# A change to a kernel

A Trainium2 kernel in Tile for eight cores. Each change is traced through the code before it is run; then its result is given, and at the end why.

## The inputs

From the reference program:

~~~python
D_MODEL = 2048
BATCH = 1
SEQ = 512
DEPTH = 1
CHUNK = 64
MIX_WIDTH = D_MODEL
SSM_WIDTH = MIX_WIDTH // 2
POOL_WIDTH = MIX_WIDTH - SSM_WIDTH
SSM_GROUP = 16
SSM_GROUPS = SSM_WIDTH // SSM_GROUP
SSM_STATE = 64
POOL_WINDOWS = (2, 4, 8, 16)
POOL_GROUPS = len(POOL_WINDOWS)
POOL_GROUP = POOL_WIDTH // POOL_GROUPS
D_FF = ((8 * D_MODEL // 3 + 255) // 256) * 256
EPS = 1e-6
DT_MIN = 1e-3
DT_MAX = 1e-1
kernel_name = "hybrid_s5_multiscale_pool_block"
_drawn_inputs = setup_float32
def setup_float32(seed: int = 0) -> dict:
    key = jax.random.key(0)
    ks = jax.random.split(key, 24)
    f32 = jnp.float32
    nrm = lambda k, shape, s: jax.random.normal(k, shape, f32) * s
    gain = lambda k, shape: 1.0 + 0.02 * jax.random.normal(k, shape, f32)
    G, P, H = SSM_GROUPS, SSM_STATE, SSM_GROUP
    lam_im0 = jnp.pi * jnp.arange(P, dtype=f32)
    return {
        "x": jax.random.normal(ks[0], (BATCH, SEQ, D_MODEL), f32),
        "norm_mix": gain(ks[1], (DEPTH, D_MODEL)),
        "w_in": nrm(ks[2], (DEPTH, D_MODEL, MIX_WIDTH), D_MODEL ** -0.5),
        "lambda_re": -0.5 + 0.01 * jax.random.normal(ks[3], (DEPTH, G, P), f32),
        "lambda_im": lam_im0 + 0.01 * jax.random.normal(ks[4], (DEPTH, G, P), f32),
        "log_step": jax.random.uniform(ks[5], (DEPTH, G), f32, math.log(DT_MIN), math.log(DT_MAX)),
        "b_re": nrm(ks[6], (DEPTH, G, P, H), (2.0 * H) ** -0.5),
        "b_im": nrm(ks[7], (DEPTH, G, P, H), (2.0 * H) ** -0.5),
        "c_re": nrm(ks[8], (DEPTH, G, H, P), (2.0 * P) ** -0.5),
        "c_im": nrm(ks[9], (DEPTH, G, H, P), (2.0 * P) ** -0.5),
        "d_skip": nrm(ks[10], (DEPTH, G, H), 1.0),
        "w_glu": nrm(ks[11], (DEPTH, SSM_WIDTH, SSM_WIDTH), SSM_WIDTH ** -0.5),
        "b_glu": nrm(ks[12], (DEPTH, SSM_WIDTH), 0.01),
        "w_pool": nrm(ks[13], (DEPTH, POOL_GROUPS, POOL_GROUP, POOL_GROUP), POOL_GROUP ** -0.5),
        "b_pool": nrm(ks[14], (DEPTH, POOL_GROUPS, POOL_GROUP), 0.01),
        "pool_scale": gain(ks[15], (DEPTH, POOL_WIDTH)),
        "w_out": nrm(ks[16], (DEPTH, MIX_WIDTH, D_MODEL), MIX_WIDTH ** -0.5),
        "norm_ffn": gain(ks[17], (DEPTH, D_MODEL)),
        "w_gate": nrm(ks[18], (DEPTH, D_MODEL, D_FF), D_MODEL ** -0.5),
        "w_up": nrm(ks[19], (DEPTH, D_MODEL, D_FF), D_MODEL ** -0.5),
        "w_down": nrm(ks[20], (DEPTH, D_FF, D_MODEL), D_FF ** -0.5),
        "norm_final": gain(ks[21], (D_MODEL,)),
    }
def setup_float32(seed=0):
    import zlib
    import numpy as np
    out = dict(_drawn_inputs(seed))
    spreads = {}
    factors = {'norm_mix': 4.434,
     'lambda_re': 64.0,
     'lambda_im': 31.0,
     'log_step': 31.904,
     'b_re': 43.608,
     'b_im': 44.04,
     'c_re': 43.84,
     'c_im': 43.552,
     'b_glu': 186.409,
     'b_pool': 8.0,
     'pool_scale': 5.025,
     'norm_ffn': 12.511,
     'norm_final': 21.157}
    for name, (base, spread) in spreads.items():
        noise = np.random.default_rng([zlib.crc32(name.encode()), seed]).standard_normal(out[name].shape)
        drawn = base * np.exp(spread * noise) if base else spread * noise
        out[name] = __import__('jax').numpy.asarray(drawn.astype(out[name].dtype))
    for name, factor in factors.items():
        out[name] = (out[name] * factor).astype(out[name].dtype)
    return out
def setup_inputs():
    return {k: jnp.asarray(v).astype(jnp.bfloat16) for k, v in setup_float32(0).items()}
~~~

## The kernel

This version passes the check below. Parts that the changes do not touch are left out, as marked.

~~~python
from contextlib import ExitStack
import ml_dtypes
import numpy as np
import concourse.bass as bass
from concourse import mybir
F32 = mybir.dt.float32
BF = mybir.dt.bfloat16
ALU = mybir.AluOpType
ACT = mybir.ActivationFunctionType
AX = ("core_a", "core_b", "hbm")
NCH = 64
T = 8
L = 512
D = 2048
DFF = 704
EPS = 1e-6
TWO_PI = 6.283185307179586
C1 = 6.28125
C2 = float(np.float32(0.0019350051879882812))
C3 = TWO_PI - C1 - C2
MAGIC = 12582912.0
def input_shard_spec():
    g = (None, AX)
    return {
        "x": (None, AX, None),
        "w_out": (None, None, AX),
        "w_glu": (None, None, AX),
        "b_glu": g,
        "lambda_re": g + (None,),
        "lambda_im": g + (None,),
        "log_step": g,
        "b_re": g + (None, None),
        "b_im": g + (None, None),
        "c_re": g + (None, None),
        "c_im": g + (None, None),
        "d_skip": g + (None,),
        "norm_ffn": g,
        "w_gate": (None, None, AX),
        "w_up": (None, None, AX),
        "w_down": (None, AX, None),
    }
def _consts():
    p = np.arange(128)
    f = {}
    f["ident"] = np.eye(128)
    f["halves"] = p[:, None] % 64 == p[None, :] % 64
    f["tok"] = p[:, None] % 64 == np.arange(64)[None, :]
    f["mult"] = np.tile(np.concatenate([np.arange(8), 8.0 * np.arange(NCH), np.arange(9)]), (128, 1))
    gp = p // 64
    f["gp"] = np.stack([gp == 0, gp == 1, -1.0 * (gp == 0), -1.0 * (gp == 1)], 1)
    cg = (p // 16) % 2
    f["cg"] = np.stack([cg == 0, cg == 1], 1)
    f["sel"] = p[:, None] % 16 == np.arange(16)[None, :]
    f["zeros"] = np.zeros((128, 32))
    f["bd"] = p[:, None] // 16 == p[None, :] // 16
    f["jsum"] = p[:, None] % 32 == p[None, :] % 32
    off, cols, n = {}, [], 0
    for k, v in f.items():
        off[k] = (n, n + v.shape[1])
        n += v.shape[1]
        cols.append(v.astype(np.float32))
    fc = np.concatenate(cols, 1).astype(ml_dtypes.bfloat16)
    band = np.zeros((8, 128, 176), ml_dtypes.bfloat16)
    for r in range(8):
        w = (2, 4, 8, 16)[r // 2]
        d = np.arange(144)[None, :] - p[:, None]
        full = np.where((d >= 0) & (d < w), 1.0 / w, 0.0) - (d == 0)
        band[r, :, 0:144] = full
        cnt = np.minimum(np.arange(1, 17), w)[None, :]
        first = np.where((d[:, :16] >= 0) & (d[:, :16] < w), 1.0 / cnt, 0.0) - (d[:, :16] == 0)
        hi = first.astype(ml_dtypes.bfloat16)
        band[r, :, 144:160] = hi
        band[r, :, 160:176] = first - hi.astype(np.float64)
    return fc, off, band.reshape(1024, 176)
def kernel(tc, ins, outs):
    nc = tc.nc
    mul, add, sub = ALU.mult, ALU.add, ALU.subtract
    fc_np, off, band_np = _consts()
    fc_d = nc.inline_tensor(fc_np, name="c_bf")
    band_d = nc.inline_tensor(band_np, name="c_band")
    V, G, S, P, TE = nc.vector, nc.gpsimd, nc.sync, nc.scalar, nc.tensor
    pools = {}
    def open_pool(name, kind="sbuf", **kw):
        es = ExitStack()
        p = es.enter_context((tc.sbuf_pool if kind == "sbuf" else tc.psum_pool)(name=name, bufs=1, **kw))
# ... lines 86 to 92 stand in the diff
        pool = "sb" if name in KEEP else "pa" if name in PA else "pb" if name in PB else "pc" if name in PC else "mid" if "ps2" not in pools else "pb"
        return pools[pool].tile(shape, dt, name=name, **kw)
    sb, es_sb = open_pool("sb")
# ... lines 96 to 113 stand in the diff
    P.dma_start(out=nmx[:], in_=ins["norm_mix"][0].rearrange("(k p) -> k p", p=128))
    vec = t("vec", [12, 128], BF)
    ls = t("ls", [4, 2], BF)
# ... lines 117 to 122 stand in the diff
    S.dma_start(out=w_in[:, :, 0, :], in_=wsrc[:, :, bass.ds(pid * 128, 128)])
    S.dma_start(out=fc[:, 320:], in_=fc_d[:, 320:])
    cf = {k: fc[:, a:b] for k, (a, b) in off.items()}
    ident, sel, zeros32 = cf["ident"], cf["sel"], cf["zeros"]
    cn = [t("cnr", [128, 64], BF), t("cni", [128, 64], BF)]
    bn = [t("bnr", [128, 4, 16], BF), t("bni", [128, 4, 16], BF)]
    for i, nm in enumerate(("re", "im")):
        S.dma_start(out=bn[i][:], in_=ins["b_" + nm][0].rearrange("(q g) p h -> (g p) q h", g=2))
    for i, nm in enumerate(("re", "im")):
        S.dma_start(out=cn[i][:], in_=ins["c_" + nm][0].rearrange("g h p -> (g h) p"))
    wv_load = S.dma_start(out=w_in[:, :, 1, :], in_=wsrc[:, :, bass.ds(pid * 128 + 1024, 128)])
    band = t("band", [128, 176], BF)
    S.dma_start(out=band[:], in_=band_d[bass.ds(pid * 128, 128), :])
    vecb = t("vecb", [20, 128], BF)
    S.dma_start(out=vecb[0:8, :], in_=ins["b_pool"][0].rearrange("k (e p) -> (k e) p", p=128))
    S.dma_start(out=vecb[8:16, :], in_=ins["pool_scale"][0].rearrange("(k p) -> k p", p=128))
    S.dma_start(out=vecb[16:18, :], in_=ins["norm_ffn"][0].rearrange("(k p) -> k p", p=128))
    S.dma_start(out=vecb[18:19, :], in_=ins["b_glu"][:, :])
    S.dma_start(out=vecb[19:20, :], in_=ins["d_skip"][0].rearrange("g h -> (g h)").unsqueeze(0))
    wp = t("wp", [128, 8, 256], BF)
    S.dma_start(out=wp[:], in_=ins["w_pool"][0].rearrange("k (e p) d -> p (k e) d", p=128))
    w_out = t("w_out", [128, 16, 256], BF)
    S.dma_start(out=w_out[:, 8:16], in_=ins["w_out"][0, 1024:2048].rearrange("(k p) n -> p k n", p=128))
# ... lines 146 to 153 stand in the diff
        d = S.dma_start(out=out, in_=in_)
# ... lines 155 to 172 stand in the diff
    hT = [[t(f"hT{i}{k}", [128, 8, 256], BF) for k in range(2)] for i in range(2)]
    ho = t("ho", [128, 8, 8, 16], BF)
    st_own, st = t("st_own", [128, 4]), t("st", [128, 8, 4])
    state = {}
    def collective(shared, n):
        es = ExitStack()
        state["cc"] = es.enter_context(tc.collective(replica_groups=[list(range(8))], shared_outs=[x[:] for x in shared], sems=n))
        state["sems"] = list(state["cc"].sems)
        return es
    def send(dst, src, **kw):
        cc, sem = state["cc"], state["sems"].pop(0)
        inc = cc.remote_dma_broadcast_einops(dst, src, remote_sem=sem, **kw)
# ... lines 185 to 195 stand in the diff
    halves = t("halves", [128, 128])
    V.tensor_copy(halves[:], cf["halves"])
# ... lines 198 to 214 stand in the diff
    G.tensor_tensor(r64[:], ms[:], mhalf[:, 0:1], ALU.pow)
    xraw = t("xraw", [128, 16, 64], BF)
    xg = [t(f"xg{i}", [128, 4, 2, 64]) for i in range(2)]
    gmv = gm[:].rearrange("p (h i k) -> p i k h", h=2, i=2)
    def gained(i):
        V.tensor_tensor(xg[i][:], tps[i], gmv[:, i].unsqueeze(3).to_broadcast([128, 4, 2, 64]), mul)
        P.copy(xraw[:].rearrange("p (h i k) t -> p i k h t", h=2, i=2)[:, i], tps[i])
# ... lines 222 to 323 stand in the diff
        for gp in range(2):
            V.tensor_scalar(c2[:, gp], cn[i][:], gpf[:, 4 + gp:5 + gp], None, mul)
        cps = r([128, 128], BF)
        TE.transpose(cps[:], c2[:].rearrange("p g s -> p (g s)"), ident)
# ... lines 328 to 338 stand in the diff
    G.tensor_copy(rho[:], em[:, :, 8:9].unsqueeze(1).to_broadcast([128, 2, 4, NCH]))
    G.memset(rho[:, :, :, 0:1], 0.0)
    def xk(i, kk, h):
        return xT[i][:].rearrange("p R (k h t) -> p R k h t", k=4, h=2)[:, :, kk, h, :]
    order = [(i, kk, h) for i in range(2) for kk in range(4) for h in range(2)]
    u = t("u", [128, 512], BF)
    pu = h2([128, 512])
    for n, (i, kk, h) in enumerate(order):
        TE.matmul(pu[:], w_in[:, 8 * h + 4 * i + kk, 0, :], xk(i, kk, h), start=(n == 0), stop=(n == 15))
    P.copy(u[:], pu[:])
    WT = t("WT", [128, 2, 8, 128], BF)
    for i in range(2):
        wps = r([128, 8, 128], BF)
        for l in range(8):
            TE.transpose(wps[:, l, :], ZM[i][0][:, l].rearrange("p q g h -> p (q g h)"), ident)
        if i:
            P.copy(WT[:, i], wps[:])
        else:
            V.tensor_copy(WT[:, i], wps[:])
    vbp = r([128, 20], BF)
    TE.transpose(vbp[:], vecb[:], ident[0:20, 0:20])
    vB = t("vB", [128, 20])
    V.tensor_copy(vB[:], vbp[:])
    bpool, pscale, gffn, bglu, dsk = vB[:, 0:8], vB[:, 8:16], vB[:, 16:18], vB[:, 18:19], vB[:, 19:20]
    Kb = t("Kb", [128, 8, 128], BF)
    bdb = cf["bd"].unsqueeze(1).to_broadcast([128, 4, 128])
    for hf in range(2):
        kps = r([128, 4, 128])
        for l in range(4):
            for i in range(2):
                TE.matmul(kps[:, l, :], ZM[i][0][:, 4 * hf + l].rearrange("p q g h -> p (q g h)"), CT[i][:], start=(i == 0), stop=(i == 1))
        if hf == 0:
            k0 = t("k0", [128, 128])
            V.tensor_tensor(k0[:], kps[:, 0, :], cf["bd"], mul)
            V.scalar_tensor_tensor(Kb[:, 0, :], ident, dsk, k0[:], mul, add)
# ... lines 374 to 385 stand in the diff
        for R in range(8):
            TE.matmul(pv[64 * (R % 2):64 * (R % 2) + 64, R // 2, :], xk(i, kk, h)[:, R, :], w_in[:, 8 * h + 4 * i + kk, 1, :], start=(n == 0 and R < 2), stop=(n == 15), tile_position=(0, 64 * (R % 2)), skip_group_check=True)
    v_sb = t("v_sb", [128, 4, 128], BF)
    P.copy(v_sb[:], pv[:])
    cc1.close()
    es_pa.close()
    es_pc = open_pool("pc", reuse_waits="tile")[1]
    pl_own, pl = t("pl_own", [128, 512], BF), t("pl", [128, 8, 512], BF)
    g_own = t("g_own", [128, 512], BF)
    gT = [t(f"gT{i}", [128, 8, 256], BF) for i in range(2)]
    y_own = [t(f"y_own{i}", [128, 256], BF) for i in range(2)]
# ... lines 397 to 403 stand in the diff
    t1, t2 = t("t1", [128, 2, 4, NCH]), t("t2", [128, 2, 4, NCH])
    for i in range(2):
        V.tensor_tensor(t1[:, i], bri[:, i], cosc, mul)
        V.tensor_tensor(t2[:, i], bri[:, i], sinc, mul)
    zin = t("zin", [128, 2, 4, NCH])
    V.tensor_tensor(zin[:, 0], t1[:, 0], t2[:, 1], add)
    V.tensor_tensor(zin[:, 1], t1[:, 1], t2[:, 0], sub)
    z = t("z", [128, 2, 4, NCH])
    V.tensor_tensor_scan(z[:].rearrange("p i q c -> p (i q c)"), rho[:].rearrange("p i q c -> p (i q c)"), zin[:].rearrange("p i q c -> p (i q c)"), 0.0, mul, add)
    t3, t4 = t("t3", [128, 2, 4, NCH]), t("t4", [128, 2, 4, NCH])
    V.tensor_tensor(t3[:], z[:], cb, mul)
    V.tensor_tensor(t4[:], z[:], sbb, mul)
# ... lines 416 to 440 stand in the diff
        for ct in range(2):
            for dt_ in range(2):
                TE.matmul(fp[:, ct], wpT[:, k, dt_, 128 * ct:128 * ct + 128], w_out[:, 8 + 2 * k + dt_, :], start=(dt_ == 0 and ct == 0), stop=(dt_ == 1), skip_group_check=True)
        P.copy(wf[:, 2 * k:2 * k + 2], fp[:])
    bs = t("bs", [128, 8], BF)
    G.tensor_tensor(bs[:], bpool, pscale, mul)
    bp = r([128, 512])
    for kt in range(2):
        for k in range(8):
            TE.matmul(bp[:, kt:kt + 1], w_out[:, 8 + k, 128 * kt:128 * kt + 128], bs[:, k:k + 1], start=(k == 0), stop=(k == 7))
    bpo = t("bpo", [128, 2])
    V.tensor_copy(bpo[:], bp[:, 0:2])
    for tt in range(8):
        for i in range(2):
            for q in range(4):
                TE.matmul(yps[32 * q:32 * q + 32, 1:64, tt], ZM[i][1][:, tt, q].rearrange("p g h -> p (g h)"), Sx[i][:, q, 0:63], start=False, stop=(tt == 7 and i == 1), tile_position=(0, 32 * q), skip_group_check=True)
    yf = yps[:].rearrange("p c s -> p (c s)")
    for hf in range(2):
        P.activation(g_own[:, 256 * hf:256 * hf + 256], yf[:, 256 * hf:256 * hf + 256], ACT.Gelu)
        send(gT[hf][:], g_own[:, 256 * hf:256 * hf + 256], repeat=AGP)
    for hf in range(2):
        pg = r([128, 256])
        for k in range(8):
            TE.matmul(pg[:], w_glu[:, k, :], gT[hf][:, k, :], start=(k == 0), stop=(k == 7))
        sg = t(f"sg{hf}", [128, 256])
        P.activation(sg[:], pg[:], ACT.Sigmoid, bias=bglu)
        V.tensor_tensor(y_own[hf][:], sg[:], g_own[:, 256 * hf:256 * hf + 256], mul)
        send(yT[hf][:], y_own[hf][:], repeat=AGP)
    h32 = [t(f"h32{i}", [128, 2, 256]) for i in range(2)]
    sq = t("sq", [128, 2, 512], BF)
    H = [h2([128, 2, 256], name=f"H{hf}") for hf in range(2)]
    for hf in range(2):
        for kt in range(2):
            for k in range(8):
                TE.matmul(H[hf][:, kt], wf[:, k, 128 * kt:128 * kt + 128], pl[:, k, 256 * hf:256 * hf + 256], start=(k == 0 and kt == 0), stop=False, skip_group_check=True)
    for hf in range(2):
        ts_ = slice(256 * hf, 256 * hf + 256)
        for kt in range(2):
# ... lines 479 to 486 stand in the diff
    stp = r([128, 512])
    for a in range(4):
        for kt in range(2):
            TE.matmul(stp[:, a:a + 1], sq[:, kt, 128 * a:128 * a + 128], ones_bf[:], start=(kt == 0), stop=(kt == 1))
    V.tensor_copy(st_own[:], stp[:, 0:4])
    send(st[:], st_own[:], repeat=AGP)
    cc2.close()
    es_ps.close()
    es_pc.close()
# ... lines 496 to 501 stand in the diff
    wload(wd[0:64, 5], ins["w_down"][0, 640:704])
    part = [t(f"part{a}", [128, D], BF) for a in range(4)]
    recv = [t(f"recv{a}", [128, D], BF) for a in range(4)]
    yo = [t(f"yo{a}", [128, 512], BF) for a in range(4)]
    fin = [t(f"fin{a}", [128, 8, 512], BF) for a in range(4)]
    cc3 = collective([*recv, *fin], 8)
    def f(shape, dt=F32):
        return ps.tile(shape, dt, name="f", tag="f", bufs=6)
    ff = t("ff", [128, 6, 512], BF)
    rff = t("rff", [128, 512])
    def gate_up(hf, js):
        ts_ = slice(256 * hf, 256 * hf + 256)
        tiles = {j: f([128, 2, 256]) for j in js}
        for kt in range(2):
            for R in range(8):
                k = 2 * R + kt
                st_, sp_ = (kt == 0 and R == 0), (kt == 1 and R == 7)
                rhs = hT[hf][kt][:, R, :]
                for j in js:
                    for e, w in ((0, wg), (1, wu)):
                        if j == 5 and e:
                            continue
                        if j < 5:
                            TE.matmul(tiles[j][:, e], w[:, k, 128 * j:128 * j + 128], rhs, start=st_ and e == 0, stop=sp_, skip_group_check=True)
                        else:
                            TE.matmul(tiles[j][:, 0], w5[:, k, :], rhs, start=st_, stop=sp_, skip_group_check=True)
        for j in js:
            n = 128 if j < 5 else 64
            gp_ = tiles[j][0:n, 0]
            up_ = tiles[j][:, 1] if j < 5 else tiles[j][64:128, 0]
            gs = pools["pb"].tile([128, 256], F32, name="gs", bufs=3)
            us = pools["pb"].tile([128, 256], F32, name="us", bufs=3)
            sl = pools["pb"].tile([128, 256], F32, name="sl", bufs=3)
            V.tensor_tensor(gs[0:n], gp_, rff[0:n, ts_], mul)
            P.activation(sl[0:n], gs[0:n], ACT.Silu)
            V.tensor_tensor(us[0:n], up_, rff[128 - n:128, ts_], mul)
            G.tensor_tensor(ff[0:n, j, ts_], sl[0:n], us[0:n], mul)
    sts, rt = t("sts", [128, 4]), t("rt", [128, 4])
    V.tensor_reduce(sts[:], st[:].rearrange("p R a -> p a R"), mybir.AxisListType.X, add)
    V.tensor_scalar(sts[:], sts[:], 1.0 / D, EPS, mul, add)
    G.tensor_tensor(rt[:], sts[:], mhalf[:], ALU.pow)
    drt = t("drt", [128, 4, 128])
    V.tensor_tensor(drt[:], cf["ident"].unsqueeze(1).to_broadcast([128, 4, 128]), rt[:].unsqueeze(2).to_broadcast([128, 4, 128]), mul)
    rps = ps.tile([128, 512], F32, name="m", tag="m", bufs=2)
    TE.matmul(rps[:], ones[:], drt[:].rearrange("p a t -> p (a t)"), start=True, stop=True)
    V.tensor_copy(rff[:], rps[:])
    gate_up(0, (0, 1, 2))
    gate_up(0, (3, 4, 5))
    gate_up(1, (0, 1, 2))
    gate_up(1, (3, 4, 5))
    jsf = t("jsf", [128, 128])
    V.tensor_copy(jsf[:], cf["jsum"])
    yas, sss = {}, {}
    def down(a, j):
        pd = f([128, 512])
        for k in range(6):
            n = 128 if k < 5 else 64
            TE.matmul(pd[:], ff[0:n, k, 128 * a:128 * a + 128], wd[0:n, k, 512 * j:512 * j + 512], start=(k == 0), stop=(k == 5))
        if j % 2:
            P.copy(part[a][:, 512 * j:512 * j + 512], pd[:])
        else:
            V.tensor_copy(part[a][:, 512 * j:512 * j + 512], pd[:])
        if j == 3:
            send(recv[a][:], part[a][:], rearrange="R (S p) f -> S (R p) f")
    def resid(a):
        ya = yas[a] = ps.tile([128, 512], F32, name="m", tag="m", bufs=2)
        for j in range(4):
            TE.matmul(ya[32 * j:32 * j + 32, :], zeros32, ff[:, 0, :], start=True, stop=False, tile_position=(0, 32 * j), skip_group_check=True)
        for e in range(4):
            for j in range(4):
                R, kt = 2 * j + e // 2, e % 2
                TE.matmul(ya[32 * j:32 * j + 16, 128 * e:128 * e + 128], ho[:, R, 4 * kt + a, :], ident, start=False, stop=False, tile_position=(0, 32 * j), skip_group_check=True)
    def reduce(a):
        ya = yas[a]
        for j in range(4):
            TE.matmul(ya[32 * j:32 * j + 16, :], sel, recv[a][:, 512 * j:512 * j + 512], start=False, stop=True, tile_position=(0, 32 * j), skip_group_check=True)
        jk = pools["pb"].tile([128, 512], BF, name="jk", bufs=2)
        ss = sss[a] = t(f"ss{a}", [128, 1])
        P.activation(jk[:], ya[:], ACT.Square, accum_out=ss[:])
    def final(a):
        ya = yas[a]
        sp = f([128, 512])
        TE.matmul(sp[:, 0:1], jsf[:], sss[a][:], start=True, stop=True)
        mf, rf = t(f"mf{a}", [128, 1]), t(f"rf{a}", [128, 1])
        V.tensor_scalar(mf[:], sp[:, 0:1], 1.0 / D, EPS, mul, add)
        G.tensor_tensor(rf[:], mf[:], mhalf[:, 0:1], ALU.pow)
        V.scalar_tensor_tensor(yo[a][:], ya[:], rf[:], gfin[:], mul, mul)
        send(fin[a][:], yo[a][:], repeat=AGP)
        for j in range(4):
            dst = outs[0][0, 128 * a:128 * a + 128, 512 * j:512 * j + 512].rearrange("(R p) n -> p R n", p=16)
            S.dma_start(out=dst, in_=fin[a][32 * j:32 * j + 16, :, :])
# ... lines 593 to 606 left out
    manual.close()
# ... lines 608 to 610 left out
~~~

## The check

Each version is built for the chip and then run in the instruction-level simulator with its race detector on. The run must end, and the outputs must be finite and agree with the reference within bounds. A version can fail by a data race, a semaphore race, a deadlock, NaN or inf, wrong values, a read of memory that it has not written, or a refusal by the build. The simulator fills memory that was never written with NaN and refuses most reads of bytes that still belong to an earlier tile. Tile gives a tile its slot at its first write; tiles of one tag take their slots in the order in which the code first writes them, while other ready work may be reordered; a deadlock over slots is found when the kernel is built.

## Change 1, to the kernel above

~~~diff
--- before.py
+++ after.py
@@ -86,7 +86,7 @@
         pools[name] = p
         return p, es
     KEEP = set("wg wu w5 hT00 hT01 hT10 hT11 ho st_own st ff rff xr gfin fc vA vB ones mhalf ones_bf sts rt drt jsf".split())
-    PA = set("xo xT_own0 xT_own1 xT0 xT1 xg0 xg1 xraw w_in Zr0 Zi0 Zr1 Zi1 junk zm01 zm02 zm03 zm04 zm11 zm12 zm13 zm14 cnr cni bnr bni c20 c21 em chp chr chw smp smr smw vec vecb nmx".split())
+    PA = set("xo xT_own0 xT_own1 xT0 xT1 xg0 xg1 w_in Zr0 Zi0 Zr1 Zi1 junk zm01 zm02 zm03 zm04 zm11 zm12 zm13 zm14 cnr cni bnr bni c20 c21 em chp chr chw smp smr smw vec vecb nmx".split())
     PB = set("wd part0 part1 part2 part3 recv0 recv1 recv2 recv3 yo0 yo1 yo2 yo3 fin0 fin1 fin2 fin3".split())
     PC = set("pl_own pl g_own gT0 gT1 y_own0 y_own1 yT0 yT1 t1 t2 zin z t3 t4 h320 h321 hg0 hg1 hb sq sg0 sg1".split())
     def t(name, shape, dt=F32, **kw):
@@ -96,18 +96,16 @@
     mid, es_mid = open_pool("mid")
     pa, es_pa = open_pool("pa")
     manual = ExitStack()
-    manual.enter_context(tc.manual_schedule(engines={mybir.EngineType.PE, mybir.EngineType.DVE, mybir.EngineType.Activation, mybir.EngineType.Pool}))
+    manual.enter_context(tc.manual_schedule(engines={mybir.EngineType.SP, mybir.EngineType.PE, mybir.EngineType.DVE, mybir.EngineType.Activation, mybir.EngineType.Pool}))
     ones = t("ones", [128, 128])
     V.memset(ones[:], 1.0)
     mhalf = t("mhalf", [128, 4])
     V.memset(mhalf[:], -0.5)
     ones_bf = t("ones_bf", [128, 1], BF)
     V.memset(ones_bf[:], 1.0)
-    warm = t("warm", [128, 1])
-    P.activation(warm[:], ones[:, 0:1], ACT.Exp)
     xo = t("xo", [128, 1024], BF)
-    for h in range(2):
-        S.dma_start(out=xo[64 * h:64 * h + 64, :], in_=ins["x"][0, :, 1024 * h:1024 * h + 1024])
+    for h, q in ((0, S), (1, P)):
+        q.dma_start(out=xo[64 * h:64 * h + 64, :], in_=ins["x"][0, :, 1024 * h:1024 * h + 1024])
     fc = t("fc", [128, fc_np.shape[1]], BF)
     G.dma_start(out=fc[:, 0:320], in_=fc_d[:, 0:320])
     nmx = t("nmx", [16, 128], BF)
@@ -117,6 +115,8 @@
     P.dma_start(out=ls[:], in_=ins["log_step"][0].rearrange("(q g) -> q g", g=2))
     P.dma_start(out=vec[4:8, :], in_=ins["lambda_re"][0].rearrange("(q g) p -> q (g p)", g=2))
     P.dma_start(out=vec[8:12, :], in_=ins["lambda_im"][0].rearrange("(q g) p -> q (g p)", g=2))
+    warm = t("warm", [128, 1])
+    P.activation(warm[:], ones[:, 0:1], ACT.Exp)
     pid = S.partition_id()
     w_in = t("w_in", [128, 16, 2, 128], BF)
     wsrc = ins["w_in"][0].rearrange("(k p) n -> p k n", p=128)
@@ -146,8 +146,8 @@
     w_glu = t("w_glu", [128, 8, 128], BF)
     S.dma_start(out=w_glu[:], in_=ins["w_glu"][0].rearrange("(k p) n -> p k n", p=128))
     S.dma_start(out=w_out[:, 0:8], in_=ins["w_out"][0, 0:1024].rearrange("(k p) n -> p k n", p=128))
-    wg = t("wg", [128, 16, 640], BF)
-    wu = t("wu", [128, 16, 640], BF)
+    wg = t("wg", [128, 16, DFF], BF)
+    wu = t("wu", [128, 16, DFF], BF)
     w5 = t("w5", [128, 16, 128], BF)
     chain = []
     def wload(out, in_):
@@ -155,18 +155,18 @@
         if len(chain) >= 3:
             tc.add_manual_dep(d.ins, chain[-3].ins.name, mybir.DependencyInfo(mybir.DependencyClass.Sync, mybir.DependencyReason.DATA), reason="pace")
         chain.append(d)
+        return d
     def wsub(nm):
         return ins[nm][0].rearrange("(R e p) n -> p R e n", p=128, e=2)
-    for c0, c1 in ((0, 384), (384, 640)):
+    def wload_cols(c0, c1, after=None):
         for e in range(2):
             for R in range(0, 8, 2):
                 for w, nm in ((wg, "w_gate"), (wu, "w_up")):
-                    wload(w[:].rearrange("p (R e) n -> p R e n", e=2)[:, R:R + 2, e, c0:c1], wsub(nm)[:, R:R + 2, e, c0:c1])
-    for e, nm in ((0, "w_gate"), (1, "w_up")):
-        wload(w5[:, :, 64 * e:64 * e + 64], ins[nm][0].rearrange("(k p) n -> p k n", p=128)[:, :, 640:704])
-    gfin = t("gfin", [128, 512], BF)
-    for j in range(4):
-        S.dma_start(out=gfin[32 * j:32 * j + 32, :], in_=ins["norm_final"][512 * j:512 * j + 512].unsqueeze(0).to_broadcast([32, 512]))
+                    d = wload(w[:].rearrange("p (R e) n -> p R e n", e=2)[:, R:R + 2, e, c0:c1], wsub(nm)[:, R:R + 2, e, c0:c1])
+                    if after is not None:
+                        tc.add_manual_dep(d.ins, after.ins.name, mybir.DependencyInfo(mybir.DependencyClass.Sync, mybir.DependencyReason.DATA), reason="pace")
+                        after = None
+    wload_cols(0, 384)
     xT_own = [t(f"xT_own{i}", [128, 512], BF) for i in range(2)]
     xT = [t(f"xT{i}", [128, 8, 512], BF) for i in range(2)]
     xr = t("xr", [128, 8, 2, 64], BF)
@@ -185,11 +185,14 @@
         cc.wait_inc(sem, inc, acquire=[dst])
     AGP = "R p f -> S p R f"
     ps, es_ps = open_pool("ps1", "psum")
-    cc1 = collective([xT[0], xT[1], xr], 3)
+    cc1 = collective([xT[0], xT[1]], 2)
     def r(shape, dt=F32, name="r"):
         return ps.tile(shape, dt, name=name, tag="r", bufs=2)
     def h2(shape, dt=F32, name="h2"):
         return ps.tile(shape, dt, name=name, tag="h2", bufs=2)
+    gpf = t("gpf", [128, 6])
+    V.tensor_copy(gpf[:, 0:4], cf["gp"])
+    V.tensor_copy(gpf[:, 4:6], cf["cg"])
     junk = t("junk", [128, 1024], BF)
     ssx = t("ssx", [128, 2])
     P.activation(junk[:, 0:512], xo[:, 0:512], ACT.Square, accum_out=ssx[:, 0:1])
@@ -198,17 +201,52 @@
     V.scalar_tensor_tensor(junk[:, 512:1024], xo[:, 512:1024], 1.0, xo[:, 512:1024], mul, mul, accum_out=ssx[:, 1:2])
     gps = h2([128, 16], BF)
     TE.transpose(gps[:], nmx[:], ident[0:16, 0:16])
+    pss = h2([128, 512])
+    TE.matmul(pss[:, 0:1], halves[:], ssx[:, 1:2], start=True, stop=False)
+    TE.matmul(pss[:, 0:1], halves[:], ssx[:, 0:1], start=False, stop=True)
     tps = []
     for i in range(2):
         tp = r([128, 4, 128], BF)
         for kk in range(4):
             TE.transpose(tp[:, kk, :], xo[:, 512 * i + 128 * kk:512 * i + 128 * kk + 128], ident)
         tps.append(tp[:].rearrange("p k (h t) -> p k h t", h=2))
+    V.tensor_copy(vec[0:4, :].rearrange("q (g p) -> q g p", g=2), ls[:].unsqueeze(2).to_broadcast([4, 2, 64]))
+    vps = r([128, 12], BF)
+    TE.transpose(vps[:], vec[:], ident[0:12, 0:12])
+    vA = t("vA", [128, 12])
+    V.tensor_copy(vA[:], vps[:])
+    lam_r, lam_i = vA[:, 4:8], vA[:, 8:12]
+    step = t("step", [128, 4])
+    P.activation(step[:], vA[:, 0:4], ACT.Exp)
+    lq, l2, inv = t("lq", [128, 4]), t("l2", [128, 4]), t("inv", [128, 4])
+    are, th = t("are", [128, 4]), t("th", [128, 4])
+    a0, _ = off["mult"]
+    em = t("em", [128, 4, 9])
+    n0, fr = t("n0", [128, 4]), t("fr", [128, 4])
+    def chain1():
+        V.tensor_tensor(lq[:], lam_r, lam_r, mul)
+        V.tensor_tensor(l2[:], lam_i, lam_i, mul)
+        V.tensor_tensor(th[:], lam_i, step[:], mul)
+        V.tensor_tensor(are[:], lam_r, step[:], mul)
+        V.tensor_scalar(n0[:], th[:], 1.0 / TWO_PI, MAGIC, mul, add)
+        V.tensor_tensor(em[:], are[:].unsqueeze(2).to_broadcast([128, 4, 9]), fc[:, a0 + 72:a0 + 81].unsqueeze(1).to_broadcast([128, 4, 9]), mul)
+        P.activation(em[:], em[:], ACT.Exp)
+        V.tensor_scalar(n0[:], n0[:], -MAGIC, None, add)
+        V.tensor_tensor(lq[:], lq[:], l2[:], add)
+        V.scalar_tensor_tensor(fr[:], n0[:], -C1, th[:], mul, add)
+        V.reciprocal(inv[:], lq[:])
+        V.scalar_tensor_tensor(fr[:], n0[:], -C2, fr[:], mul, add)
+    def trig(E_, nm, n, mcol, mid=None):
+        fl, rn, w = (t(nm + x, [128, 2, 4, n]) for x in "prw")
+        E_.scalar_tensor_tensor(fl[:, 0], fr[:].unsqueeze(2).to_broadcast([128, 4, n]), 1.0 / TWO_PI, fc[:, mcol:mcol + n].unsqueeze(1).to_broadcast([128, 4, n]), mul, mul)
+        E_.tensor_scalar(fl[:, 1], fl[:, 0], 0.25, None, add)
+        E_.tensor_scalar(rn[:], fl[:], MAGIC, -MAGIC, add, add)
+        E_.tensor_tensor(w[:], fl[:], rn[:], sub)
+        o = t(nm + "o", [128, 2, 4, n])
+        P.activation(o[:], w[:], ACT.Sin, scale=6.283185)
+        return o
     gm = t("gm", [128, 16])
     V.tensor_copy(gm[:], gps[:])
-    pss = h2([128, 512])
-    TE.matmul(pss[:, 0:1], halves[:], ssx[:, 1:2], start=True, stop=False)
-    TE.matmul(pss[:, 0:1], halves[:], ssx[:, 0:1], start=False, stop=True)
     ms = t("ms", [128, 1])
     V.tensor_scalar(ms[:], pss[:, 0:1], 1.0 / D, EPS, mul, add)
     r64 = t("r64", [128, 1])
@@ -222,102 +260,59 @@
     gained(0)
     dr = t("dr", [128, 64])
     V.tensor_scalar(dr[:], cf["tok"], r64[:], 0.5, mul, mul)
+    chain1()
     prx = h2([128, 512])
     TE.matmul(prx[:, 0:64], ones[:], dr[:], start=True, stop=True)
     rbc = prx[:, 0:64].unsqueeze(1).to_broadcast([128, 8, 64])
-    V.tensor_copy(vec[0:4, :].rearrange("q (g p) -> q g p", g=2), ls[:].unsqueeze(2).to_broadcast([4, 2, 64]))
     for i in range(2):
         if i:
             gained(1)
         xs = V.tensor_tensor(xT_own[i][:].rearrange("p (k t) -> p k t", t=64), xg[i][:].rearrange("p k h t -> p (k h) t"), rbc, mul)
         send(xT[i][:], xT_own[i][:], repeat=AGP)
-    send(xr[:], xraw[:].rearrange("d (S m) t -> d S m t", m=2), rearrange="R d S m t -> S d R m t")
     tc.add_manual_dep(wv_load.ins, xs.ins.name, mybir.DependencyInfo(mybir.DependencyClass.Sync, mybir.DependencyReason.DATA), reason="pace")
-    vps = r([128, 12], BF)
-    TE.transpose(vps[:], vec[:], ident[0:12, 0:12])
-    vA = t("vA", [128, 12])
-    V.tensor_copy(vA[:], vps[:])
-    lam_r, lam_i = vA[:, 4:8], vA[:, 8:12]
     wsc = h2([128, 512])
     for _ in range(8):
         TE.matmul(wsc[:], ident, xo[:, 0:512], start=True, stop=True)
-    step = t("step", [128, 4])
-    P.activation(step[:], vA[:, 0:4], ACT.Exp)
-    are, th = t("are", [128, 4]), t("th", [128, 4])
-    V.tensor_tensor(are[:], lam_r, step[:], mul)
-    V.tensor_tensor(th[:], lam_i, step[:], mul)
-    a0, _ = off["mult"]
-    em = t("em", [128, 4, 9])
-    V.tensor_tensor(em[:], are[:].unsqueeze(2).to_broadcast([128, 4, 9]), fc[:, a0 + 72:a0 + 81].unsqueeze(1).to_broadcast([128, 4, 9]), mul)
-    P.activation(em[:], em[:], ACT.Exp)
-    n0 = t("n0", [128, 4])
-    V.tensor_scalar(n0[:], th[:], 1.0 / TWO_PI, None, mul)
-    V.tensor_scalar(n0[:], n0[:], MAGIC, None, add)
-    V.tensor_scalar(n0[:], n0[:], -MAGIC, None, add)
-    fr = t("fr", [128, 4])
-    V.scalar_tensor_tensor(fr[:], n0[:], -C1, th[:], mul, add)
-    V.scalar_tensor_tensor(fr[:], n0[:], -C2, fr[:], mul, add)
-    V.scalar_tensor_tensor(fr[:], n0[:], -C3, fr[:], mul, add)
-    V.tensor_scalar(fr[:], fr[:], 1.0 / TWO_PI, None, mul)
-    def trig(E_, nm, n, mcol):
-        fl, rn, w = (t(nm + x, [128, 2, 4, n]) for x in "prw")
-        E_.tensor_tensor(fl[:, 0], fr[:].unsqueeze(2).to_broadcast([128, 4, n]), fc[:, mcol:mcol + n].unsqueeze(1).to_broadcast([128, 4, n]), mul)
-        E_.tensor_scalar(fl[:, 1], fl[:, 0], 0.25, None, add)
-        E_.tensor_scalar(rn[:], fl[:], MAGIC, None, add)
-        E_.tensor_scalar(rn[:], rn[:], -MAGIC, None, add)
-        E_.tensor_tensor(w[:], fl[:], rn[:], sub)
-        E_.tensor_scalar(w[:], w[:], 0.5, -0.5, ALU.min, ALU.max)
-        o = t(nm + "o", [128, 2, 4, n])
-        P.activation(o[:], w[:], ACT.Sin, scale=6.283185)
-        return o
     scs = trig(V, "sm", 8, a0)
     pr, pi = t("pr", [128, 4, 8]), t("pi", [128, 4, 8])
     V.tensor_tensor(pr[:], em[:, :, 0:8], scs[:, 1], mul)
     V.tensor_tensor(pi[:], em[:, :, 0:8], scs[:, 0], mul)
     M = [t("Mr", [128, 4, 2]), t("Mi", [128, 4, 2])]
-    q1, q2, inv = t("q1", [128, 4]), t("q2", [128, 4]), t("inv", [128, 4])
     nr = t("nr", [128, 4])
+    qa = [t(f"qa{i}", [128, 4]) for i in range(4)]
     V.tensor_scalar(nr[:], pr[:, :, 1], -1.0, None, add)
-    V.tensor_tensor(q1[:], lam_r, lam_r, mul)
-    V.tensor_tensor(q2[:], lam_i, lam_i, mul)
-    V.tensor_tensor(q1[:], q1[:], q2[:], add)
-    V.reciprocal(inv[:], q1[:])
-    q3, q4 = t("q3", [128, 4]), t("q4", [128, 4])
-    V.tensor_tensor(q3[:], nr[:], lam_r, mul)
-    V.tensor_tensor(q4[:], pi[:, :, 1], lam_i, mul)
-    V.tensor_tensor(q3[:], q3[:], q4[:], add)
-    V.tensor_tensor(M[0][:, :, 0], q3[:], inv[:], mul)
-    V.tensor_tensor(q3[:], pi[:, :, 1], lam_r, mul)
-    V.tensor_tensor(q4[:], nr[:], lam_i, mul)
-    V.tensor_tensor(q3[:], q3[:], q4[:], sub)
-    V.tensor_tensor(M[1][:, :, 0], q3[:], inv[:], mul)
-    V.tensor_copy(M[0][:, :, 1], pr[:, :, 1])
-    V.tensor_copy(M[1][:, :, 1], pi[:, :, 1])
-    gpf = t("gpf", [128, 6])
-    V.tensor_copy(gpf[:, 0:4], cf["gp"])
-    V.tensor_copy(gpf[:, 4:6], cf["cg"])
+    V.tensor_tensor(qa[1][:], pi[:, :, 1], lam_i, mul)
+    V.tensor_tensor(qa[2][:], pi[:, :, 1], lam_r, mul)
+    V.tensor_tensor(qa[0][:], nr[:], lam_r, mul)
+    V.tensor_tensor(qa[3][:], nr[:], lam_i, mul)
+    V.tensor_tensor(qa[0][:], qa[0][:], qa[1][:], add)
+    V.tensor_tensor(qa[2][:], qa[2][:], qa[3][:], sub)
+    V.tensor_tensor(M[0][:, :, 0], qa[0][:], inv[:], mul)
+    V.tensor_tensor(M[1][:, :, 0], qa[2][:], inv[:], mul)
+    G.tensor_copy(M[0][:, :, 1], pr[:, :, 1])
+    G.tensor_copy(M[1][:, :, 1], pi[:, :, 1])
     ZM = [[t(f"ZM{i}{k}", [128, 8, 4, 2, 16], BF) for k in range(2)] for i in range(2)]
-    def cmul(E_, out_r, out_i, ar, ai, br, bi, shape, nm):
-        p1, p2 = t(nm + "1", shape), t(nm + "2", shape)
-        E_.tensor_tensor(p1[:], ar, br, mul)
-        E_.tensor_tensor(p2[:], ai, bi, mul)
-        E_.tensor_tensor(out_r, p1[:], p2[:], sub)
-        p3, p4 = t(nm + "3", shape), t(nm + "4", shape)
-        E_.tensor_tensor(p3[:], ar, bi, mul)
-        E_.tensor_tensor(p4[:], ai, br, mul)
-        E_.tensor_tensor(out_i, p3[:], p4[:], add)
+    def cmul(E1, E2, out_r, out_i, ar, ai, br, bi, shape, nm):
+        p1, p2, p3, p4 = (t(nm + x, shape) for x in "1234")
+        E2.tensor_tensor(p3[:], ar, bi, mul)
+        E1.tensor_tensor(p1[:], ar, br, mul)
+        E1.tensor_tensor(p2[:], ai, bi, mul)
+        E2.tensor_tensor(p4[:], ai, br, mul)
+        E1.tensor_tensor(out_r, p1[:], p2[:], sub)
+        E2.tensor_tensor(out_i, p3[:], p4[:], add)
     def zpart(E_, k, yv, masked):
         X = [t(f"Xr{k}", [128, 4, 16]), t(f"Xi{k}", [128, 4, 16])]
         Z = [t(f"Zr{k}", [128, 8, 4, 16], BF), t(f"Zi{k}", [128, 8, 4, 16], BF)]
         mb = [m[:, :, k].unsqueeze(2).to_broadcast([128, 4, 16]) for m in M]
-        cmul(E_, X[0][:], X[1][:], mb[0], mb[1], yv[0], yv[1], [128, 4, 16], f"xm{k}")
+        cmul(E_, E_, X[0][:], X[1][:], mb[0], mb[1], yv[0], yv[1], [128, 4, 16], f"xm{k}")
         pb = [p_[:].rearrange("p q l -> p l q").unsqueeze(3).to_broadcast([128, 8, 4, 16]) for p_ in (pr, pi)]
         xq = [x[:].unsqueeze(1).to_broadcast([128, 8, 4, 16]) for x in X]
-        cmul(E_, Z[0][:], Z[1][:], pb[0], pb[1], xq[0], xq[1], [128, 8, 4, 16], f"zm{k}")
+        cmul(E_, G, Z[0][:], Z[1][:], pb[0], pb[1], xq[0], xq[1], [128, 8, 4, 16], f"zm{k}")
         for i in range(2):
             for gp in range(2):
                 m = gpf[:, gp + (2 if (i and k) else 0):][:, 0:1]
                 masked(ZM[i][k][:, :, :, gp, :].rearrange("p l q h -> p (l q) h"), Z[i][:].rearrange("p l q c -> p (l q) c"), m)
+    zpart(V, 0, [bn[0][:], bn[1][:]], lambda o, x, m: V.tensor_scalar(o, x, m, None, mul))
     Yc, CT = [t("Yr", [128, 4, 16]), t("Yi", [128, 4, 16])], []
     for i in range(2):
         c2 = t(f"c2{i}", [128, 2, 64], BF)
@@ -328,11 +323,6 @@
         ct = t(f"CT{i}", [128, 128], BF)
         P.activation(ct[:], cps[:], ACT.Copy, scale=1.0 if i == 0 else -1.0)
         CT.append(ct)
-        cv = ct[:].rearrange("p (q g h) -> p q g h", q=4, g=2)
-        G.tensor_tensor(Yc[i][:], cv[:, :, 0], cv[:, :, 1], add)
-        if i:
-            G.tensor_scalar(Yc[i][:], Yc[i][:], -1.0, None, mul)
-    zpart(V, 0, [bn[0][:], bn[1][:]], lambda o, x, m: V.tensor_scalar(o, x, m, None, mul))
     cho = trig(V, "ch", NCH, a0 + 8)
     sinc, cosc = cho[:, 0], cho[:, 1]
     rho = t("rho", [128, 2, 4, NCH])
@@ -374,12 +364,23 @@
             V.tensor_tensor(Kb[:, 1:4], kps[:, 1:4], bdb[:, 0:3], mul)
         else:
             V.tensor_tensor(Kb[:, 4:8], kps[:], bdb, mul)
+    wpT = t("wpT", [128, 4, 2, 256], BF)
+    for k in range(4):
+        for dt_ in range(2):
+            tp = r([128, 256], BF)
+            for ct in range(2):
+                TE.transpose(tp[:, 128 * ct:128 * ct + 128], wp[:, 2 * k + ct, 128 * dt_:128 * dt_ + 128], ident)
+            P.activation(wpT[:, k, dt_], tp[:], ACT.Copy, scale=pscale[:, 2 * k + dt_:2 * k + dt_ + 1])
     psB = ps.tile([128, 4, 512], F32, name="psB")
     u8 = u[:].rearrange("p (c s) -> p c s", s=T)
     for s_ in range(8):
         for i in range(2):
             for q in range(4):
                 TE.matmul(psB[:, q, 64 * i:64 * i + 64], WT[32 * q:32 * q + 32, i, 7 - s_, :], u8[32 * q:32 * q + 32, :, s_], start=(s_ == 0 and i == 0), stop=(s_ == 7 and i == 1), tile_position=(32 * q, 0), skip_group_check=True)
+    for i in range(2):
+        cv = CT[i][:].rearrange("p (q g h) -> p q g h", q=4, g=2)
+        G.tensor_tensor(Yc[i][:], cv[:, :, 0], cv[:, :, 1], add)
+    G.tensor_scalar(Yc[1][:], Yc[1][:], -1.0, None, mul)
     zpart(G, 1, [Yc[0][:], Yc[1][:]], lambda o, x, m: P.activation(o, x, ACT.Copy, scale=m))
     pv = h2([128, 4, 128])
     for n, (i, kk, h) in enumerate(order):
@@ -397,7 +398,17 @@
     yT = [t(f"yT{i}", [128, 8, 256], BF) for i in range(2)]
     hg = [t(f"hg{i}", [128, 2, 256], BF) for i in range(2)]
     hb = t("hb", [128, 2, 512], BF)
-    cc2 = collective([pl, *gT, *yT, *hT[0], *hT[1], ho, st], 11)
+    cc2 = collective([pl, xr, *gT, *yT, *hT[0], *hT[1], ho, st], 12)
+    pp = r([128, 512])
+    TE.matmul(pp[:, 0:16], v_sb[:, 0, :], band[:, 144:160], start=True, stop=False, skip_group_check=True)
+    TE.matmul(pp[:, 0:16], v_sb[:, 0, :], band[:, 160:176], start=False, stop=False, skip_group_check=True)
+    TE.matmul(pp[:, 16:144], v_sb[:, 0, :], band[:, 16:144], start=False, stop=False, skip_group_check=True)
+    for a in range(1, 4):
+        n = min(144, 512 - 128 * a)
+        TE.matmul(pp[:, 128 * a:128 * a + n], v_sb[:, a, :], band[:, 0:n], start=False, stop=(a == 3), skip_group_check=True)
+    P.copy(pl_own[:], pp[:])
+    send(pl[:], pl_own[:], repeat=AGP)
+    send(xr[:], xraw[:].rearrange("d (S m) t -> d S m t", m=2), rearrange="R d S m t -> S d R m t")
     bri = psB[:, :, 0:128].rearrange("p q (i c) -> p i q c", i=2)
     cb = cosc.unsqueeze(1).to_broadcast([128, 2, 4, NCH])
     sbb = sinc.unsqueeze(1).to_broadcast([128, 2, 4, NCH])
@@ -416,25 +427,9 @@
     Sx = [t("Sr", [128, 4, NCH], BF), t("Si", [128, 4, NCH], BF)]
     V.tensor_tensor(Sx[0][:], t3[:, 0], t4[:, 1], sub)
     V.tensor_tensor(Sx[1][:], t3[:, 1], t4[:, 0], add)
-    pp = r([128, 512])
-    TE.matmul(pp[:, 0:16], v_sb[:, 0, :], band[:, 144:160], start=True, stop=False, skip_group_check=True)
-    TE.matmul(pp[:, 0:16], v_sb[:, 0, :], band[:, 160:176], start=False, stop=False, skip_group_check=True)
-    TE.matmul(pp[:, 16:144], v_sb[:, 0, :], band[:, 16:144], start=False, stop=False, skip_group_check=True)
-    for a in range(1, 4):
-        n = min(144, 512 - 128 * a)
-        TE.matmul(pp[:, 128 * a:128 * a + n], v_sb[:, a, :], band[:, 0:n], start=False, stop=(a == 3), skip_group_check=True)
-    P.copy(pl_own[:], pp[:])
-    send(pl[:], pl_own[:], repeat=AGP)
     yps = h2([128, 64, 8])
     for l in range(8):
         TE.matmul(yps[:, :, l:8], Kb[:, l, :], u8[:, :, 0:8 - l], start=(l == 0), stop=False, skip_group_check=True)
-    wpT = t("wpT", [128, 4, 2, 256], BF)
-    for k in range(4):
-        for dt_ in range(2):
-            tp = r([128, 256], BF)
-            for ct in range(2):
-                TE.transpose(tp[:, 128 * ct:128 * ct + 128], wp[:, 2 * k + ct, 128 * dt_:128 * dt_ + 128], ident)
-            P.activation(wpT[:, k, dt_], tp[:], ACT.Copy, scale=pscale[:, 2 * k + dt_:2 * k + dt_ + 1])
     wf = t("wf", [128, 8, 256], BF)
     for k in range(4):
         fp = r([128, 2, 256])
@@ -479,8 +474,9 @@
             for k in range(8):
                 TE.matmul(H[hf][:, kt], w_out[:, k, 128 * kt:128 * kt + 128], yT[hf][:, k, :], start=False, stop=(k == 7), skip_group_check=True)
             V.scalar_tensor_tensor(h32[hf][:, kt].rearrange("p (R t) -> p R t", t=64), H[hf][:, kt].rearrange("p (R t) -> p R t", t=64), bpo[:, kt:kt + 1], xr[:].rearrange("p R k t -> p k R t")[:, kt, 4 * hf:4 * hf + 4], add, add)
-            V.tensor_scalar(hg[hf][:, kt], h32[hf][:, kt], gffn[:, kt:kt + 1], None, mul)
+            hgi = V.tensor_scalar(hg[hf][:, kt], h32[hf][:, kt], gffn[:, kt:kt + 1], None, mul)
             send(hT[hf][kt][:], hg[hf][:, kt], repeat=AGP)
+            hlast = hgi
             G.tensor_copy(hb[:, kt, ts_], h32[hf][:, kt])
             P.activation(sq[:, kt, ts_], h32[hf][:, kt], ACT.Square)
     send(ho[:], hb[:].rearrange("d k (a S p) -> d (k a) S p", a=4, S=8), rearrange="R d m S p -> S d R m p")
@@ -496,6 +492,12 @@
     es_mid.close()
     ps, es_ps = open_pool("ps2", "psum", reuse_waits="tile")
     es_pb = open_pool("pb", reuse_waits="tile")[1]
+    wload_cols(384, DFF, after=hlast)
+    for e, w in ((0, wg), (1, wu)):
+        G.tensor_copy(w5[:, :, 64 * e:64 * e + 64], w[:, :, 640:704])
+    gfin = t("gfin", [128, 512], BF)
+    for j in range(4):
+        S.dma_start(out=gfin[32 * j:32 * j + 32, :], in_=ins["norm_final"][512 * j:512 * j + 512].unsqueeze(0).to_broadcast([32, 512]))
     wd = t("wd", [128, 6, D], BF)
     for k in range(5):
         wload(wd[:, k], ins["w_down"][0, 128 * k:128 * k + 128])
~~~

### Trace

1. The hunks, in diff order.
 - `PA`: `xraw` leaves the set, so `t` puts it in `mid`.
 - `manual_schedule`: SP joins PE, DVE, Activation and Pool. `warm` moves behind the P loads. The second half of `xo` is loaded on P.
 - `wg`, `wu`: 640 to 704 columns. `wload` returns its DMA. `wload_cols` replaces the loop, the `w5` loads go, and `gfin` moves.
 - `cc1`: outputs `xT[0], xT[1]`, 2 semaphores. `gpf` moves up.
 - `pss`, the `vec` fill, `vps` (PSUM tag `r`), `vA` and `step` move up, before `gm`. `chain1` and a new `trig` are defined.
 - `chain1()` is called after `dr`; the `xr` send leaves `cc1`; `cmul` is split between two engines; `qa0..3` replace `q3` and `q4`.
 - `zpart(V, 0, ...)` moves before the `CT` loop; `Yc` and `wpT` move around `psB`.
 - `cc2`: `xr` added, 12 semaphores; `pp` and the `pl` send move up, followed by the `xr` send.
 - Tail: `hlast`, `wload_cols(384, DFF, after=hlast)`, and `w5` filled by G copies.

2. `xraw` in `mid`. It is written by `P.copy(xraw...)` in `gained`, and read by the send that now stands after `cc2` opens, when `pa` is already closed. `es_mid.close()` comes after `cc2.close()`, so the bytes live long enough. Closed.

3. Space. `wg` and `wu` grow by 16·64·2 = 2048 B per partition each.
 - `sb` comes to about 83.8 KB: 45056 for `wg`/`wu`, 16384 for the `hT` tiles, 4096 for `w5`, 6144 for `ff`, and the rest.
 - `mid` comes to about 53.4 KB with `xraw`, and `pa` to about 63.9 KB without it.
 - The sum is near 201 KB. The Trainium skill's SBUF page gives about 208 KiB usable (212992 B), so some 11 KB remain.
 - `pc` (about 52 KB) is smaller than `pa`. `sb` plus `pb` (about 106 KB) is near 190 KB. It fits.

4. SP in program order. Can `wv_load`, which waits on `xs`, hold up something that `xs` needs? `xs` needs `xo`, `nmx`, `vec`, `ls` and `fc`. Those come from P, from G, or from SP DMAs ahead of `wv_load` (`xo` half 0, `fc[:, 320:]`). Nothing behind `wv_load` on SP feeds `xs`. No cycle on SP here.

5. `gpf` moved up reads `cf["gp"]` and `cf["cg"]`, columns 401 to 406 of `fc`. These lie in `fc[:, 320:]`, loaded on S earlier in the code. Closed.

6. PSUM tags before the first send: `r` has `bufs=2` and `h2` has `bufs=2`. The `h2` tiles in order are `gps` (slot 0), `pss` (slot 1), `prx` (slot 0), `wsc` (slot 1).
 - `prx` needs `gps` free. Its reader `V.tensor_copy(gm[:], gps[:])` stands before `prx` on V.
 - `wsc` needs `pss` free. Its reader, the `ms` `tensor_scalar`, also stands earlier. The `h2` tag works.

7. The `r` tiles in order of first write.
 - Trip i=0 of the `tps` loop: `tp = r([128, 4, 128], BF)`, slot 0.
 - Trip i=1: slot 1.
 - Third: `vps = r([128, 12], BF)`, first written by `TE.transpose(vps[:], vec[:], ident[0:12, 0:12])`. It needs slot 0, so every access to the first `tp` must be finished.

8. Who reads the first `tp`? Only `gained(0)`: `V.tensor_tensor(xg[i][:], tps[i], ...)` and `P.copy(xraw..., tps[i])`. The list `tps` holds views of the PSUM tiles, not copies. In the new code `gained(0)` stands after `gm`, `ms`, `r64` and `xg`, and all of those stand after `V.tensor_copy(vA[:], vps[:])`.

9. Could V run `gained(0)` before the `vA` copy? DVE is in the `manual_schedule` engine set, so its instructions keep the order in which they are written. Its order is: `vec` fill, `vA` copy, `gm` copy, `ms`, then the `gained(0)` multiply. So:
 - the V copy into `vA` waits for the PE transpose into `vps`;
 - that transpose waits for slot 0 of `r`;
 - slot 0 waits for the V multiply in `gained(0)`;
 - that multiply is behind the `vA` copy on V.

 The cycle closes with no timing in it.

10. A second arm through P: `P.activation(step[:], vA[:, 0:4], ACT.Exp)` reads `vA` and stands before `P.copy(xraw...)` of `gained(0)`. Activation is in manual order too. P therefore waits for `vA`, and its own release of slot 0 is behind that wait. Both readers of the first `tp` are blocked.

11. Does another slot offer a way out? `psB` is a separate tag and first written later. `r` is `ps.tile(shape, dt, name=name, tag="r", bufs=2)`, so `vps` has no slots of its own. Slot 1 holds the second `tp`, read only by `gained(1)`, still later. In the code before the change, `vps` stood after the loop that calls `gained(1)`, so both `tp` tiles were already read; moving the block up removed that order.

12. Remaining places, briefly.
 - Semaphores: `cc1` has two sends for 2. `cc2` has `pl`, `xr`, two `gT`, two `yT`, four `hT`, `ho` and `st`, which is 12 for 12.
 - `w5`: G copies columns 640:704 of `wg` and `wu`, which are SBUF to SBUF and legal for GpSimd. The k index is 2R+e on both sides, and the loads for 384:704 are issued before the copies in the code.
 - `hlast` is the V instruction of hf=1, kt=1. It is traced before `wload_cols(384, DFF, after=hlast)`, so that wait points backwards.

13. `trig` drops the clamp to ±0.5 and `chain1` drops the C3 term. With `fl` minus its rounded value, `w` stays within ±0.5, and C3 is tiny. The arithmetic gives no visible fault, and it would only matter after the cycle.

14. Weighing: steps 7 to 10 give a certain cycle over the two `r` slots, on every schedule that keeps the manual order of PE, DVE and Activation. It is met when the kernel is built, before any value exists. No operand fault or lack of space was found that would refuse the kernel earlier. The forecast is a deadlock over the slots of tag `r`: `vps` waits for the first `tp`, whose readers wait behind the `vA` copy on V and behind a reader of `vA` on P.

Verdict before the run: it deadlocks (chance of passing: 3 in 100).

### Result

The version deadlocked.

~~~text
concourse.bass_interp.DeadlockException: Deadlock detected!
Tile r_216 (needed by I-217, InstMatmult from kernel.py::215) is waiting for a slot of tag 'r' (without tag= or offset=, a tile's tag is its name) of pool 'ps1' (bufs=2); all of that tag's slots are held by r_205, r_210.
If the tiles on a line above must be live at the same time, raise bufs= for their tag or give some of them another tag.
Core 0, ins I-138, InstDMACopy from kernel.py::133 deadlocked waiting for instruction I-262, InstTensorTensor from kernel.py::270 to complete in instruction I-138
Core 0, ins I-140, InstDMACopy from kernel.py::135 deadlocked waiting for instruction I-138, InstDMACopy from kernel.py::133 to start in instruction I-140
Core 0, ins I-142, InstDMACopy from kernel.py::137 deadlocked waiting for instruction I-140, InstDMACopy from kernel.py::135 to start in instruction I-142
Core 0, ins I-143, InstDMACopy from kernel.py::138 deadlocked waiting for instruction I-142, InstDMACopy from kernel.py::137 to start in instruction I-143
Core 0, ins I-144, InstDMACopy from kernel.py::139 deadlocked waiting for instruction I-143, InstDMACopy from kernel.py::138 to start in instruction I-144
Core 0, ins I-145, InstDMACopy from kernel.py::140 deadlocked waiting for instruction I-144, InstDMACopy from kernel.py::139 to start in instruction I-145
Core 0, ins I-146, InstDMACopy from kernel.py::141 deadlocked waiting for instruction I-145, InstDMACopy from kernel.py::140 to start in instruction I-146
Core 0, ins I-148, InstDMACopy from kernel.py::143 deadlocked waiting for instruction I-146, InstDMACopy from kernel.py::141 to start in instruction I-148
Core 0, ins I-150, InstDMACopy from kernel.py::145 deadlocked waiting for instruction I-148, InstDMACopy from kernel.py::143 to start in instruction I-150
Core 0, ins I-152, InstDMACopy from kernel.py::147 deadlocked waiting for instruction I-150, InstDMACopy from kernels/ti
~~~

## Trying a fix

Steps 7 to 10 found this fault. The message's r_216 at I-217 is `vps`, and r_205 and r_210 are the two `tp` tiles; I-138 at line 133 is `wv_load`, waiting downstream for `xs`, I-262. The message is cut after I-152.

~~~diff
--- before.py
+++ after.py
@@ -212,5 +212,7 @@
         tps.append(tp[:].rearrange("p k (h t) -> p k h t", h=2))
     V.tensor_copy(vec[0:4, :].rearrange("q (g p) -> q g p", g=2), ls[:].unsqueeze(2).to_broadcast([4, 2, 64]))
-    vps = r([128, 12], BF)
+    gm = t("gm", [128, 16])
+    V.tensor_copy(gm[:], gps[:])
+    vps = h2([128, 12], BF)
     TE.transpose(vps[:], vec[:], ident[0:12, 0:12])
     vA = t("vA", [128, 12])
@@ -246,6 +248,4 @@
         P.activation(o[:], w[:], ACT.Sin, scale=6.283185)
         return o
-    gm = t("gm", [128, 16])
-    V.tensor_copy(gm[:], gps[:])
     ms = t("ms", [128, 1])
     V.tensor_scalar(ms[:], pss[:, 0:1], 1.0 / D, EPS, mul, add)
~~~

`vps` takes the slot of `gps`, whose only reader, the `gm` copy, now precedes the `vA` copy on V. `prx` and `wsc` then take the slots freed by the `vA` copy and by the `ms` read of `pss`, both earlier on V. The two `tp` tiles keep both slots of `r` until `gained` reads them. No bank or byte is added. The remaining risk is a second fault in the rewritten chains, the late weight loads or the moved sends, hidden so far by the deadlock. Chance of passing: 80 in 100.

The patched version passed the check.

The patched version passed, so moving `vps` to `h2` behind the `gm` copy cures the deadlock; it was not run on a chip. The block keeps its early place. The patch gives up a little freedom: V must run the `gm` copy before the `vA` copy, and the transpose into `vps` waits for the `gm` copy. For `wsc` it adds no new order: `wsc` stands behind `prx` on PE, and `prx` waits for `dr`, which stands behind the `vA` copy on V in both versions. The two hunks ran only together. The code shows no other place to mend.

## Why change 1 failed

When all slots of its tag are held, a new tile can be written only when some holder of a slot has been used for the last time, and on no in-order engine may that use stand behind something that waits for the new tile. The rule follows from the message together with the written order that `manual_schedule` keeps.

On a chip. The build stops while the instructions are being ordered, so no program exists and nothing reaches a chip.

The trace in hindsight. Steps 7 to 10 decided it and hold. Recounted: `cc2` has 12 sends for 12 semaphores, `gp` and `cg` occupy columns 401 to 406, and `wg` and `wu` come to 45056 B together.

Step 4 agrees with the message: SP is blocked by the cycle and is not its cause. The order of `h2` tiles in step 6 held for the failing version; in the patched version `vps` stands third, and each reader that must free a slot still comes early enough on V. The doubts closed in steps 2, 3, 12 and 13 concern code that the patch leaves in place, and the pass gives no sign against them.

To carry over. When a block that takes a tile of a rotating tag is moved earlier in a manually ordered kernel, list the tiles then holding the tag's slots. On each engine, check that the last uses of the one whose slot the new tile takes stand before anything that waits for the new tile.
